# A change to a kernel

A Trainium2 kernel in Tile. Each change is traced through the code before it is run; then its result is given, and at the end why.

## The inputs

From the reference program:

~~~python
D_MODEL = 1024
BATCH = 1
SEQ = 1024
DEPTH = 1
N_MIXERS = 3
EPS = 1e-6
ATTN_GROUPS = ((128, 1), (512, 4), (2048, 16))
ATTN_N_GROUPS = len(ATTN_GROUPS)
ATTN_HEADS_PER_GROUP = 8
ATTN_HEAD_DIM = 64
ATTN_BLOCK = 128
ATTN_GROUP_WIDTH = ATTN_HEADS_PER_GROUP * ATTN_HEAD_DIM
ATTN_IN_WIDTH = ATTN_N_GROUPS * 3 * ATTN_GROUP_WIDTH
CONV_CHANNELS = D_MODEL
CONV_WIDTH = 31
HGRN_EXPAND = 128
HGRN_HEADS = D_MODEL // HGRN_EXPAND
HGRN_KEY_DIM = HGRN_HEADS * HGRN_EXPAND
HGRN_HEAD_V = D_MODEL // HGRN_HEADS
HGRN_VALUE_DIM = HGRN_HEADS * HGRN_HEAD_V
HGRN_CHUNK = 64
FFN_HIDDEN = 2816
FFN_CONV_WIDTH = 3
N_ATTN_LAYERS = len(range(0, DEPTH, N_MIXERS))
N_CONV_LAYERS = len(range(1, DEPTH, N_MIXERS))
N_HGRN_LAYERS = len(range(2, DEPTH, N_MIXERS))
kernel_name = "hybrid_dilated_attn_conformer_hgrn2_trunk"
_drawn_inputs = setup_inputs
def setup_inputs(seed: int = 0) -> dict:
    key = jax.random.key(seed)
    ks = iter(jax.random.split(key, 32))
    D = D_MODEL
    F2 = 2 * FFN_HIDDEN
    def nrm(shape, scale):
        return scale * jax.random.normal(next(ks), shape, jnp.float32)
    def gain(shape):
        return 1.0 + nrm(shape, 0.02)
    return {
        "x": nrm((BATCH, SEQ, D), 1.0),
        "mixer_norm": gain((DEPTH, D)),
        "ffn_norm": gain((DEPTH, D)),
        "attn_w_in": nrm((N_ATTN_LAYERS, D, ATTN_IN_WIDTH), D ** -0.5),
        "attn_q_gain": gain((N_ATTN_LAYERS, ATTN_N_GROUPS, ATTN_HEAD_DIM)),
        "attn_k_gain": gain((N_ATTN_LAYERS, ATTN_N_GROUPS, ATTN_HEAD_DIM)),
        "attn_w_out": nrm((N_ATTN_LAYERS, ATTN_GROUP_WIDTH, D), ATTN_GROUP_WIDTH ** -0.5),
        "conv_w_in": nrm((N_CONV_LAYERS, D, 2 * CONV_CHANNELS), D ** -0.5),
        "conv_b_in": nrm((N_CONV_LAYERS, 2 * CONV_CHANNELS), 0.02),
        "conv_dw_w": nrm((N_CONV_LAYERS, CONV_WIDTH, CONV_CHANNELS), CONV_WIDTH ** -0.5),
        "conv_dw_b": nrm((N_CONV_LAYERS, CONV_CHANNELS), 0.02),
        "conv_ln_g": gain((N_CONV_LAYERS, CONV_CHANNELS)),
        "conv_ln_b": nrm((N_CONV_LAYERS, CONV_CHANNELS), 0.02),
        "conv_w_out": nrm((N_CONV_LAYERS, CONV_CHANNELS, D), CONV_CHANNELS ** -0.5),
        "conv_b_out": nrm((N_CONV_LAYERS, D), 0.02),
        "hgrn_w_in": nrm((N_HGRN_LAYERS, D, 2 * HGRN_KEY_DIM + 2 * HGRN_VALUE_DIM), D ** -0.5),
        "hgrn_lb_logits": nrm((DEPTH, HGRN_KEY_DIM), 1.0),
        "hgrn_norm_g": gain((N_HGRN_LAYERS, HGRN_VALUE_DIM)),
        "hgrn_w_out": nrm((N_HGRN_LAYERS, HGRN_VALUE_DIM, D), HGRN_VALUE_DIM ** -0.5),
        "ffn_w_up": nrm((DEPTH, D, F2), D ** -0.5),
        "ffn_conv_w": nrm((DEPTH, FFN_CONV_WIDTH, F2), FFN_CONV_WIDTH ** -0.5),
        "ffn_conv_b": nrm((DEPTH, F2), 0.02),
        "ffn_w_down": nrm((DEPTH, FFN_HIDDEN, D), FFN_HIDDEN ** -0.5),
    }
def setup_inputs(seed=0):
    import zlib
    import numpy as np
    out = dict(_drawn_inputs(seed))
    spreads = {}
    factors = {'mixer_norm': 8.0,
     'ffn_norm': 3.78,
     'attn_q_gain': 8.0,
     'attn_k_gain': 8.0,
     'ffn_conv_b': 3.773}
    for name, (base, spread) in spreads.items():
        noise = np.random.default_rng([zlib.crc32(name.encode()), seed]).standard_normal(out[name].shape)
        drawn = base * np.exp(spread * noise) if base else spread * noise
        out[name] = __import__('jax').numpy.asarray(drawn.astype(out[name].dtype))
    for name, factor in factors.items():
        out[name] = (out[name] * factor).astype(out[name].dtype)
    return out
~~~

## The kernel

This version passes the check below. Parts that the changes do not touch are left out, as marked.

~~~python
from contextlib import ExitStack
import concourse.bass as bass
import concourse.tile as tile
from concourse import mybir
from concourse.masks import make_identity
from concourse._compat import with_exitstack
F32 = mybir.dt.float32
F32R = mybir.dt.float32r
I32 = mybir.dt.int32
AF = mybir.ActivationFunctionType
ALU = mybir.AluOpType
AX = mybir.AxisListType
PSUM = bass.MemoryType.PSUM
DRAM = bass.MemoryType.DRAM
P = 128
S = 1024
D = 1024
KT = D // P
NH = 8
DH = 64
GW = NH * DH
F = 2816
NF = F // P
EPS = 1e-6
NEG = -1e30
WA = 11
WB = 10
LA = 2
T = dict(v=2.6, vs=0.85, w=3.1, norm=-0.2, val=0.6, kept=3.2, scale=2.5, hT=4.2, hs=4.45, sc=6.45,
         sm=6.5, w0=8.3, ws0=9.35, w1=10.0, ws1=11.95, mw=10.0, a0=12.2, a1=13.3, mo=12.2,
         fin=14.4, t0=4, so0=1.2, so1=1.4, so2=3.2, so3=3.3, to0=-2.2, to=-3.6, n2=3.0, n2s=5.8,
         xf=-9.8, xs=-5.0, xt=-3.5, wp=1, bd=0.5, bh=0)
@with_exitstack
def trunk(ctx: ExitStack, tc: tile.TileContext, x, mixer_norm, ffn_norm, w_in, q_gain, k_gain,
# ... lines 35 to 42 stand in the diff
    half = const.tile([P, 8], F32, name="half")
    nc.gpsimd.memset(half, -0.5)
    mask = const.tile([P, 2, 2, P], F32, name="mask")
    qpos = const.tile([P, 2], F32, name="qpos")
    mask2 = const.tile([P, P], F32, name="mask2")
    cw = const.tile([P, 4, 2 * NF], F32, name="cw")
    par = cw.rearrange("p k f -> p (k f)")[:, :P].bitcast(I32)
    nc.gpsimd.iota(par, pattern=[[1, P]], base=0, channel_multiplier=1)
    nc.vector.tensor_scalar(par, par, 1, None, op0=ALU.bitwise_and)
    nc.vector.tensor_scalar(mask2, par, NEG, None, op0=ALU.mult)
    nc.gpsimd.affine_select(out=mask2, in_=mask2, compare_op=ALU.is_ge, fill=NEG, base=0,
                            pattern=[[-1, P]], channel_multiplier=1)
    gains = const.tile([P, 6], F32, name="gains")
    dram = ctx.enter_context(tc.tile_pool(name="dram", bufs=1, space=DRAM))
    ud = {(g, hf): dram.tile([S, 264], F32, name=f"ud{g}{hf}") for g in range(3) for hf in range(2)}
    od = dram.tile([S, GW], F32, name="od")
    small = ctx.enter_context(tc.tile_pool(name="small", bufs=4))
    def rstd(ss, n, count):
        t = small.tile([P, 8], F32, name="ms")
        r = small.tile([P, 8], F32, name="rs")
        nc.gpsimd.tensor_scalar(t[:, :n], ss, 1.0 / count, EPS, op0=ALU.mult, op1=ALU.add)
        nc.gpsimd.tensor_tensor(r[:, :n], t[:, :n], half[:, :n], op=ALU.pow)
# ... lines 65 to 70 stand in the diff
    PQ = pq.__enter__()
    ppa = tc.tile_pool(name="ppa", bufs=1, space=PSUM, side="right", reuse_waits="tile")
    PA = ppa.__enter__()
    class Normed:
        def __init__(self, i, xt):
            self.i, self.xt = i, xt
            self.n = A.tile([P, D], F32, name="xn", tag="sm", bufs=2)
            ss = small.tile([P, 1], F32, name="ss1")
            nc.scalar.activation(self.n, xt, AF.Square, accum_out=ss)
            self.r = rstd(ss, 1, D)
        def scale(self):
            nc.vector.scalar_tensor_tensor(self.n, self.xt, self.r, gbc, op0=ALU.mult, op1=ALU.mult)
        def turn(self, q):
            pt = PA.tile([P, 4, P], F32, name="xT", tag="s", bufs=2)
            for j in range(4):
                kt = 4 * q + j
                nc.tensor.transpose(pt[:, j], self.n[:, kt * P:(kt + 1) * P], ident)
            dst = (slice(None), slice(4 * q, 4 * q + 4), slice(self.i * P, (self.i + 1) * P))
            nc.scalar.copy(hh[dst], pt)
            nc.vector.tensor_sub(hl[dst], pt, hh[dst].bitcast(F32))
    slot0 = {2: 0, 1: 8, 0: 7}
    def toks(g, t, k, c):
        return t[:, (k + slot0[g]) % (KT + 1), c * P:(c + 1) * P]
    def reorder(g, k):
        for t, copy in ((hh, nc.scalar.copy if k % 2 else nc.vector.tensor_copy), (hl, nc.gpsimd.tensor_copy)):
            src, dst = (t[:, (k + slot0[x]) % (KT + 1)] for x in (g + 1, g))
            if g == 1:
                src = src.rearrange("p (e r b n) -> p e r b n", e=2, r=4, b=2)
                dst = dst.rearrange("p (r b e n) -> p e r b n", e=2, r=4, b=2)
                for e in range(2):
                    copy(dst[:, e], src[:, e])
            else:
                src = src.rearrange("p (r b e c n) -> p b c e r n", r=4, b=2, e=2, c=4)
                dst = dst.rearrange("p (b c e r n) -> p b c e r n", r=4, b=2, e=2, c=4)
                for b in range(2):
                    for e in range(2):
                        copy(dst[:, b, :, e], src[:, b, :, e])
    def rows(g, t, c):
        t = t.rearrange("(n r) c -> r n c", r=8)
        if g == 0:
            return t[:, c * 16:(c + 1) * 16]
        if g == 1:
            r, b = divmod(c, 2)
            return t[r::4, b * 64:(b + 1) * 64]
        return t[c]
    units = [(2, 0), (2, 1), (1, 0), (1, 1), (0, 0), (0, 1)]
    last = {4: 0, 5: 1}
    Ws = {}
    def load_x(i):
        xt = A.tile([P, D], F32, name="xt", tag="wraw", bufs=4)
        nc.sync.dma_start(xt, rows(2, x, i))
        return xt
    raws = {}
    def load_raw(u, kt):
        g, hf = units[u]
        if u == 0 and kt in (3, 4):
            raw = A.tile([P, D], F32, name="raw0", tag="wraw", bufs=4)[:, :768]
            raw = raw.rearrange("p (t c) -> p t c", t=3)
        else:
            raw = AW.tile([P, 3, 256], F32, name="raw", bufs=3)
        src = w_in[kt * P:(kt + 1) * P, g * 3 * GW:(g + 1) * 3 * GW]
        nc.sync.dma_start(raw, src.rearrange("p (t c) -> p t c", t=3)[:, :, hf * 256:(hf + 1) * 256])
        raws[u, kt] = raw
    def load_w(u, kt):
        w = AW.tile([P, 2, 768], F32R, name="w", bufs=WA)
        rv = raws[u, kt].rearrange("p t c -> p (t c)")
        nc.scalar.copy(w[:, 0], rv)
        (nc.vector if kt in (0, 2, 4, 5, 7) else nc.gpsimd).tensor_sub(w[:, 1], rv, w[:, 0].bitcast(F32))
        Ws[u, kt] = w
    class Block:
        def __init__(self, u, n):
            self.u = u
            self.g, self.hf = units[u]
            self.c = n
            self.has_prev = n > 0 if self.g == 0 else self.g == 1 and n % 2 == 1
            self.prev = None
            self.pT, self.pt = {}, {}
        def project(self, k):
            if k == 0:
                self.qk = PQ.tile([P, 512], F32, name="qk", bufs=2)
            a, b = toks(self.g, hh, k, self.c), toks(self.g, hl, k, self.c)
# ... lines 152 to 154 left out
            nc.tensor.matmul(self.qk, b, w[:, 0, :512], start=False, stop=k == KT - 1)
        def project_v(self, k):
            if k == 0:
                self.vp = PA.tile([P, 256], F32, name="vp", bufs=1)
            a, b = toks(self.g, hh, k, self.c), toks(self.g, hl, k, self.c)
# ... lines 160 to 162 left out
            nc.tensor.matmul(self.vp, b, w[:, 0, 512:], start=False, stop=k == KT - 1)
        def norm(self):
            self.qn = A.tile([P, 8, DH], F32, name="qn", bufs=2)
            nc.scalar.activation(self.qn.rearrange("p h d -> p (h d)"), self.qk, AF.Square)
            ss = small.tile([P, 8], F32, name="ss8")
            nc.vector.tensor_reduce(ss, self.qn, axis=AX.X, op=ALU.add)
            self.r = rstd(ss, 8, DH)
        def scale(self):
            nc.vector.tensor_tensor(self.qn, self.qk.rearrange("p (h d) -> p h d", d=DH),
                                    self.r[:, :, None].to_broadcast([P, 8, DH]), op=ALU.mult)
        def values(self):
            self.v = v = A.tile([P, 4, 2, DH], F32R, name="v", bufs=4)
            vv = self.vp.rearrange("p (h d) -> p h d", h=4)
            nc.scalar.copy(v[:, :, 0], vv)
            nc.vector.tensor_sub(v[:, :, 1], vv, v[:, :, 0].bitcast(F32))
        def own(self, z, e):
            hd = slice(e * DH, (e + 1) * DH)
# ... lines 180 to 182 left out
        def kept(self):
            self.kT = kT = A.tile([P, 2, 2, 2 * P], F32R, name="kT", bufs=2)
            for e in range(2):
                hd = slice(e * DH, (e + 1) * DH)
                for z in range(2):
# ... lines 188 to 190 left out
                    elif self.prev.has_prev:
# ... lines 192 to 195 left out
        def heads_T(self):
            self.tr = PA.tile([P, 4, P], F32, name="tr", tag="tr", bufs=2)
            for j in range(4):
                nc.tensor.transpose(self.tr[:, j], self.qn[:, 2 * j:2 * j + 2], ident)
        def heads_split(self):
            g, tr = self.g, self.tr
            self.qT = qT = A.tile([P, 2, 2, P], F32R, name="qT", bufs=2)
            kT = self.kT
            gq, gk = gains[:, g:g + 1], gains[:, 3 + g:4 + g]
            if self.has_prev:
                parts = [(slice(0, P), kT[:, 0, :, P:], kT[:, 1, :, P:])]
            else:
                parts = [(slice(e * DH, (e + 1) * DH), self.own(0, e), self.own(1, e)) for e in range(2)]
            nc.scalar.activation(qT[:, 0], tr[:, 0:2], AF.Copy, scale=gq)
            for hd, high, _ in parts:
                nc.scalar.activation(high, tr[hd, 2:4], AF.Copy, scale=gk[hd])
            nc.vector.scalar_tensor_tensor(qT[:, 1], tr[:, 0:2], gq, qT[:, 0].bitcast(F32),
                                           op0=ALU.mult, op1=ALU.subtract)
            for hd, high, low in parts:
                nc.vector.scalar_tensor_tensor(low, tr[hd, 2:4], gk[hd], high.bitcast(F32),
                                               op0=ALU.mult, op1=ALU.subtract)
        def scores(self):
            self.lo = lo = 0 if self.has_prev else P
            self.nk = 2 if self.has_prev else 1
            sc = [PA.tile([P, 2, 2 * P], F32, name=f"s{e}", tag="s", bufs=2) for e in range(2)]
            for p in range(2):
                for n, (zq, zk) in enumerate(((0, 0), (0, 1), (1, 0))):
# ... lines 223 to 226 left out
                    for e in range(2):
                        hd = slice(e * DH, (e + 1) * DH)
                        nc.tensor.matmul(sc[e][:, p], self.qT[hd, zq, p], self.kT[hd, zk, p],
                                         start=f, stop=l)
            if self.has_prev:
                src = [sc[h % 2][:, h // 2] for h in range(4)]
            else:
                src = [sc[h // 2][:, 0, h % 2 * P:(h % 2 + 1) * P] for h in range(4)]
            self.src = src
        def softmax(self):
            g, hf, c, lo, src = self.g, self.hf, self.c, self.lo, self.src
            if self.u not in last:
                st = A.tile([P, 264], F32, name="ust", bufs=2)
            else:
                self.mt = A.tile([P, 3, 264], F32, name="mt", bufs=2)
                for z, gg in enumerate([gg for gg in range(3) if gg != g]):
                    nc.sync.dma_start(self.mt[:, z], rows(g, ud[gg, hf], c))
                st = self.mt[:, 2]
            self.st = st
            self.sm = sm = A.tile([P, 4, 2 * P], F32, name="sm", tag="sm", bufs=2)
            m = mask[:, g].rearrange("p a b -> p (a b)")[:, lo:] if g < 2 else mask2
            for h in range(4):
                nc.vector.tensor_tensor_reduce(
                    out=sm[:, h, lo:], in0=src[h], in1=m, op0=ALU.add, op1=ALU.min,
                    scale=-1.0, scalar=3e38, accum_out=st[:, 256 + h:257 + h])
                nc.scalar.activation(sm[:, h, lo:], sm[:, h, lo:], AF.Exp, scale=-1.0,
                                     bias=st[:, 256 + h:257 + h], accum_out=st[:, 260 + h:261 + h])
        def weights_T(self, p):
            lo, nk = self.lo, self.nk
            self.pt[p] = pt = PA.tile([P, 2, nk, P], F32, name="pt", tag="tr", bufs=2)
            for e in range(2):
                for j in range(nk):
                    nc.tensor.transpose(pt[:, e, j], self.sm[:, 2 * p + e, lo + j * P:lo + (j + 1) * P],
                                        ident)
        def weights_split(self, p):
            nk, pt = self.nk, self.pt[p]
            self.pT[p] = pT = A.tile([P, 2, 2, nk, P], F32R, name="pT", tag="pt", bufs=2)
            nc.scalar.copy(pT[:, 0], pt)
            nc.vector.tensor_sub(pT[:, 1], pt, pT[:, 0].bitcast(F32))
        def attend(self, p):
            nk, pT = self.nk, self.pT[p]
            vs = (self.prev.v, self.v) if self.has_prev else (self.v,)
            if p == 0:
                self.uo = PA.tile([P, 4, 2, DH], F32, name="u", bufs=1)
# ... lines 271 to 278 left out
        def finish(self):
            g, hf, c, st, uo = self.g, self.hf, self.c, self.st, self.uo
            nc.vector.tensor_reduce(st[:, 0:256].rearrange("p (h d) -> p h d", h=4),
                                    uo.rearrange("p h z d -> p h d z"), axis=AX.X, op=ALU.add)
            if self.u in last:
                self.merge()
            else:
                nc.sync.dma_start(rows(g, ud[g, hf], c), st)
        def merge_weights(self):
            if self.u not in last:
                return
            mt = self.mt
            nm = small.tile([P, 4], F32, name="nm")
            neg, sums = mt[:, :, 256:260], mt[:, :, 260:264]
            nc.vector.tensor_reduce(nm, neg.rearrange("p g h -> p h g"), axis=AX.X, op=ALU.min)
            e = small.tile([P, 3, 4], F32, name="e")
            nc.vector.tensor_tensor(e, nm[:, None, :].to_broadcast([P, 3, 4]), neg, op=ALU.subtract)
            nc.scalar.activation(e, e, AF.Exp)
            z3 = small.tile([P, 3, 4], F32, name="z3")
            nc.gpsimd.tensor_tensor(z3, e, sums, op=ALU.mult)
            z = small.tile([P, 4], F32, name="z")
            nc.gpsimd.tensor_add(z, z3[:, 0], z3[:, 1])
            nc.gpsimd.tensor_add(z, z, z3[:, 2])
            self.e, self.z = e, z
        def merge_others(self):
            if self.u not in last:
                return
            mt = self.mt
            rz = small.tile([P, 4], F32, name="rz")
            nc.vector.reciprocal(rz, self.z)
            self.f = f = small.tile([P, 3, 4], F32, name="f")
            nc.gpsimd.tensor_tensor(f, self.e, rz[:, None, :].to_broadcast([P, 3, 4]), op=ALU.mult)
            self.o3 = o3 = [mt[:, gg, 0:256].rearrange("p (h d) -> p h d", h=4) for gg in range(2)]
            for gg in range(2):
                nc.gpsimd.tensor_tensor(o3[gg], o3[gg], f[:, gg, :, None].to_broadcast([P, 4, DH]),
                                        op=ALU.mult)
            nc.gpsimd.tensor_add(o3[0], o3[0], o3[1])
        def merge(self):
            hf = self.hf
            o = A.tile([P, 4, DH], F32, name="o", bufs=2)
            nc.vector.tensor_tensor(o, self.st[:, 0:256].rearrange("p (h d) -> p h d", h=4),
                                    self.f[:, 2, :, None].to_broadcast([P, 4, DH]), op=ALU.mult)
            nc.gpsimd.tensor_add(o, o, self.o3[0])
            self.o = o.rearrange("p h d -> p (h d)")
            if self is not blocks[-1]:
                nc.sync.dma_start(rows(self.g, od, self.c)[..., hf * 256:(hf + 1) * 256], self.o)
    plan = []
    def at(t, f, *args):
        plan.append((t, len(plan), f, args))
    xs = {}
    def get_x(i):
        xs[i] = load_x(i)
    def get_gain():
        nc.sync.dma_start(gbc, mixer_norm.to_broadcast([P, D]))
    def first(i):
        xs[i] = Normed(i, xs[i])
    def tp_gains():
        grow = A.tile([P, 4, P], F32, name="grow", tag="qn", bufs=2)[:6, 0]
        for t in range(2):
            nc.sync.dma_start(grow[0:3, t * DH:(t + 1) * DH], q_gain)
            nc.sync.dma_start(grow[3:6, t * DH:(t + 1) * DH], k_gain)
        tp = PA.tile([P, 512], F32, name="tp", tag="tr", bufs=2)
        nc.tensor.transpose(tp[:, :6], grow, ident[:6, :6])
        nc.vector.tensor_scalar(gains[:, 0:3], tp[:, 0:3], DH ** -0.5, None, op0=ALU.mult)
        nc.vector.tensor_copy(gains[:, 3:6], tp[:, 3:6])
    def make_masks():
        places = A.tile([P, 8, P], F32, name="kpos", tag="wraw", bufs=4)
# ... lines 346 to 349 left out
        kp = PA.tile([P, 4, P], F32, name="kp", tag="tr", bufs=2)
        for g in range(2):
            nc.tensor.transpose(kp[:, g], kpos[:, g], ident)
        nc.vector.tensor_copy(qpos, kp[:, 0:2, 0])
        for g in range(2):
            for j, beyond in enumerate((ALU.is_lt, ALU.is_gt)):
                nc.vector.tensor_scalar(mask[:, g, j], kpos[:, g], qpos[:, g:g + 1], NEG, op0=beyond,
                                        op1=ALU.mult)
    blocks = [Block(u, n) for u in range(6) for n in range(8)]
    early = [(-20, -19.6, -19.35, -18), (-19.1, -17.8, -17.65, .5)]
    for i in range(8):
        t = early[i] if i < 2 else (8 * i - 12, 8 * i + T["xf"], 8 * i + T["xs"], 8 * i + T["xt"])
        at(t[0], get_x, i)
        at(t[1], first, i)
        at(t[2], lambda i: xs[i].scale(), i)
        at(t[3], lambda i: xs[i].turn(0), i)
        at(t[3] + .1, lambda i: xs[i].turn(1), i)
    at(-19.4, get_gain)
    at(2.5, tp_gains)
    at(90, make_masks)
    for g, i in ((1, 16), (0, 32)):
        for k in range(KT):
            at(8 * (i - 1) + T["vs"] * (k - 1) + T["v"] + .02, reorder, g, k)
    SP = WA - KT
    for u in range(6):
        wt = {}
        for kt in range(KT):
            if u == 0:
                t = lead = (-19.5, -19.3, -19.2)[kt] if kt < 3 else -18 + .1 * kt
            elif kt < SP:
                t = 64 * u - 32 + T["wp"] + 4 * kt
                lead = t - 3
            else:
                t = 64 * u - KT + max((kt - SP) * T["vs"] + T["v"] + .01, kt - SP + T["w"])
                lead = max(t - 8, 64 * u - KT + (kt - SP - 3) * 1. + T["w"] + .5) if kt < SP + 3 else wt[kt - 3] + .3
            wt[kt] = t
            at(lead, load_raw, u, kt)
            at(t, load_w, u, kt)
    for i, b in enumerate(blocks):
        b.prev = blocks[i - 1] if b.has_prev else None
        for k in range(KT):
            at(8 * i + k, b.project, k)
            at(8 * i + T["vs"] * k + T["v"], b.project_v, k)
        e = 8 * i + 8
        for name, (step, *args) in dict(
                norm=(b.norm,), val=(b.values,), kept=(b.kept,), scale=(b.scale,), hT=(b.heads_T,),
                hs=(b.heads_split,), sc=(b.scores,), sm=(b.softmax,), w0=(b.weights_T, 0),
                ws0=(b.weights_split, 0), w1=(b.weights_T, 1), ws1=(b.weights_split, 1),
                mw=(b.merge_weights,), a0=(b.attend, 0), a1=(b.attend, 1), mo=(b.merge_others,),
# ... lines 399 to 619 stand in the diff
_SQUEEZE = {"x", "attn_w_in", "attn_q_gain", "attn_k_gain", "attn_w_out", "ffn_w_up", "ffn_conv_w",
            "ffn_w_down"}
def kernel(**inputs):
    import numpy as np
    import concourse.bacc as bacc
    from concourse.bass_utils import run_bass_kernel_spmd
    nc = bacc.Bacc("TRN2", target_bir_lowering=False, num_devices=1, dynamic_dma_scratch_size=1024)
    arrays, args = {}, []
    for name in _INS:
        a = np.asarray(inputs[name])
        if name in _SQUEEZE:
            a = a.reshape(a.shape[1:])
        a = np.ascontiguousarray(a)
        arrays[f"in_{name}"] = a
        args.append(nc.dram_tensor(f"in_{name}", a.shape, mybir.dt.from_np(a.dtype),
                                   kind="ExternalInput").ap())
    o = nc.dram_tensor("out", (S, D), F32, kind="ExternalOutput").ap()
    with tile.TileContext(nc) as tc:
        trunk(tc, *args, o)
    r = run_bass_kernel_spmd(nc, [arrays], core_ids=[0])
    return r.results[0]["out"].reshape(1, S, D)
~~~

## The check

Each version is built for the chip and then run in the instruction-level simulator with its race detector on. The run must end, and the outputs must be finite and agree with the reference within bounds. A version can fail by a data race, a semaphore race, a deadlock, NaN or inf, wrong values, a read of memory that it has not written, or a refusal by the build. The simulator fills memory that was never written with NaN and refuses most reads of bytes that still belong to an earlier tile. Tile gives a tile its slot at its first write; tiles of one tag take their slots in the order in which the code first writes them, while other ready work may be reordered; a deadlock over slots is found when the kernel is built. The race detector takes semaphore waits and drains, with what follows from them, as order. Queue order serves between TensorE's matmuls and transposes, except in the row-tile case below; on another engine it does not order a compute instruction's write after an earlier compute instruction's read, whatever the distance. It also counts as data races, when nothing orders them, two engines on one PSUM bank and 32-partition quadrant, reads included; two matmuls from different row tiles of one tiling mode into one bank and quadrant; and two Pool instructions in which different Q7 cores both read or both write the same 16 partitions, the cores being counted from each operand's start partition. A wait on an engine's compute instruction covers its earlier compute instructions. Most reads of SBUF or PSUM bytes last written under another tensor's name are refused, padding included.

## Change 1, to the kernel above

~~~diff
--- before.py
+++ after.py
@@ -35,8 +35,6 @@
           w_out, w_up, conv_w, conv_b, w_down, out):
     nc = tc.nc
     const = ctx.enter_context(tc.tile_pool(name="const", bufs=1))
-    hh = const.tile([P, KT + 1, S], F32R, name="hh")
-    hl = const.tile([P, KT + 1, S], F32R, name="hl")
     ident = const.tile([P, P], F32, name="ident")
     make_identity(nc, ident)
     gbc = const.tile([P, D], F32, name="gbc")
@@ -65,6 +63,8 @@
         return r[:, :n]
     pw = tc.tile_pool(name="pw", bufs=1, side="left", reuse_waits="tile")
     AW = pw.__enter__()
+    hh = AW.tile([P, KT + 1, S], F32R, name="hh")
+    hl = AW.tile([P, KT + 1, S], F32R, name="hl")
     pa = tc.tile_pool(name="pa", bufs=1, side="right", reuse_waits="tile")
     A = pa.__enter__()
     pq = tc.tile_pool(name="pq", bufs=1, space=PSUM, side="left", reuse_waits="tile")
@@ -399,221 +399,363 @@
                 fin=(b.finish,)).items():
             late = not b.has_prev and (T["bd"] if name in ("sc", "sm") else T["bh"] if name in ("hT", "hs") else 0)
             at(e + T[name] + late, step, *args)
-    Bs = {}
-    wo = {}
     N = 8 * len(blocks)
+    xd = dram.tile([S, D], F32, name="xd")
+    gd = dram.tile([F, S], F32, name="gd")
+    class M:
+        wo, ol, oT, x1, n2, h = {}, {}, {}, {}, {}, {}
+    def wide(name):
+        return M.B.tile([P, D], F32, name=name, tag="wide", bufs=11)
+    def ring(name, shape):
+        return M.B.tile(shape, F32R, name=name, tag="ring", bufs=12)
     def load_wo(kt):
-        wo[kt] = A.tile([P, D], F32, name="wraw", tag="wraw", bufs=4)
-        nc.sync.dma_start(wo[kt], w_out[kt * P:(kt + 1) * P, :])
+        M.wo[kt] = A.tile([P, D], F32, name="wraw", tag="wraw", bufs=4)
+        nc.sync.dma_start(M.wo[kt], w_out[kt * P:(kt + 1) * P, :])
     def second_phase():
         nonlocal pw
         pw.__exit__(None, None, None)
         pw = tc.tile_pool(name="pb", bufs=1, side="left", reuse_waits="tile")
-        Bs["B"] = B = pw.__enter__()
-        Bs["x1"] = [None] * 8
+        M.B = pw.__enter__()
         nc.sync.dma_start(gbc, ffn_norm.to_broadcast([P, D]))
-    def split_wo(kt):
-        wo[kt] = split(wo[kt], nc.gpsimd if kt == 1 else nc.vector)
-    def split(raw, eng):
-        B = Bs["B"]
-        h = B.tile(list(raw.shape), F32R, name="wh", tag="w", bufs=WB)
-        l = B.tile(list(raw.shape), F32R, name="wl", tag="w", bufs=WB)
+    def split(raw, name, eng):
+        h, l = (ring(name + z, list(raw.shape)) for z in "hl")
         nc.scalar.copy(h, raw)
         eng.tensor_sub(l, raw, h.bitcast(F32))
         return h, l
+    def split_wo(kt):
+        M.wo[kt] = split(M.wo[kt], "wo", nc.gpsimd if kt == 1 else nc.vector)
     def load_x1(i):
-        Bs["x1"][i] = Bs["B"].tile([P, D], F32, name=f"x1_{i}", tag="x1", bufs=8)
-        tc.keep_in_program_order(nc.sync.dma_start(Bs["x1"][i], x[i * P:(i + 1) * P, :]))
-    ols, oTs, n2 = {}, {}, {}
+        M.x1[i] = wide("x1")
+        nc.sync.dma_start(M.x1[i], x[i * P:(i + 1) * P, :])
     def load_o(i):
-        ol = A.tile([P, GW], F32, name="ol", tag="qn", bufs=2)
-        if i < 7:
-            nc.sync.dma_start(ol, od[i * P:(i + 1) * P])
+        if i < 2:
+            ol = A.tile([P, GW], F32, name="ol", tag="qn", bufs=2)
         else:
-            nc.sync.dma_start(ol[:, :256], rows(0, od, i)[..., :256])
-        ols[i] = ol
+            ol = wide("ol")[:, :GW]
+        nc.sync.dma_start(ol, od[i * P:(i + 1) * P, :])
+        M.ol[i] = ol
     def turn_o(i):
         tr = PA.tile([P, 4, P], F32, name="otr", tag="tr", bufs=2)
         for j in range(4):
-            src = blocks[-1].o[:, (j - 2) * P:(j - 1) * P] if i == 7 and j > 1 else ols[i][:, j * P:(j + 1) * P]
-            nc.tensor.transpose(tr[:, j], src, ident)
-        oTs[i] = oT = A.tile([P, 2, 4, P], F32R, name="oT", tag="wraw", bufs=4)
-        h, l = oT[:, 0], oT[:, 1]
-        if i == 7:
-            tr = tr.rearrange("p j (r n) -> p j n r", r=8)
-            h, l = (t.rearrange("p j (n r) -> p j n r", r=8) for t in (h, l))
-        nc.scalar.copy(h, tr)
-        nc.vector.tensor_sub(l, tr, h.bitcast(F32))
+            nc.tensor.transpose(tr[:, j], M.ol[i][:, j * P:(j + 1) * P], ident)
+        M.oT[i] = oT = ring("oT", [P, 2, 4, P])
+        nc.scalar.copy(oT[:, 0], tr)
+        nc.vector.tensor_sub(oT[:, 1], tr, oT[:, 0].bitcast(F32))
     def out_project(i, hf):
         y = PQ.tile([P, 512], F32, name="y", tag="qk", bufs=2)
-        oT = oTs[i]
+        oT = M.oT[i]
         cs = slice(hf * 512, (hf + 1) * 512)
         for kt in range(4):
-            wh, wl = wo[kt]
+            wh, wl = M.wo[kt]
             nc.tensor.matmul(y, oT[:, 0, kt], wh[:, cs], start=kt == 0, stop=False)
             nc.tensor.matmul(y, oT[:, 0, kt], wl[:, cs], start=False, stop=False)
             nc.tensor.matmul(y, oT[:, 1, kt], wh[:, cs], start=False, stop=kt == 3)
-        x1 = Bs["x1"][i]
+        x1 = M.x1[i]
         nc.vector.tensor_add(x1[:, cs], x1[:, cs], y)
+    def norm2(i):
+        M.n2[i] = n = wide("xn")
+        ss = small.tile([P, 1], F32, name="ss1")
+        nc.scalar.activation(n, M.x1[i], AF.Square, accum_out=ss)
+        r = rstd(ss, 1, D)
+        nc.vector.scalar_tensor_tensor(n, M.x1[i], r, gbc, op0=ALU.mult, op1=ALU.mult)
+        nc.sync.dma_start(xd[i * P:(i + 1) * P, :], M.x1[i])
+    def turn2(i, q):
+        if q == 0:
+            M.h[i] = wide("h").rearrange("p (k t) -> p k t", t=P)
+        pt = PA.tile([P, 4, P], F32, name="xT", tag="s", bufs=2)
+        for j in range(4):
+            kt = 4 * q + j
+            nc.tensor.transpose(pt[:, j], M.n2[i][:, kt * P:(kt + 1) * P], ident)
+        nc.scalar.copy(M.h[i][:, 4 * q:4 * q + 4], pt)
+    def make_b1():
+        M.b1 = [M.B.tile([P, 2, 4, 512], F32R, name=f"b1{z}", bufs=1) for z in range(2)]
+    def make_bt():
+        ppe = tc.tile_pool(name="pe", bufs=1, side="right", reuse_waits="tile")
+        M.pe = ppe
+        M.E = ppe.__enter__()
+        M.bt = [M.E.tile([P, 5, 4, 512], F32R, name=f"bt{z}", bufs=1) for z in range(2)]
+    def put(dst, src, eng):
+        nc.scalar.copy(dst[0], src)
+        eng.tensor_sub(dst[1], src, dst[0].bitcast(F32))
+    def even(i):
+        c = slice(i // 2 * P, (i // 2 + 1) * P)
+        put([b[:, :, :, c] for b in M.b1], M.h[i].rearrange("p (a k) t -> p a k t", a=2), nc.gpsimd)
+    def odd(i, step):
+        c = slice(i // 2 * P, (i // 2 + 1) * P)
+        e, o = M.h[i - 1], M.h[i]
+        e0, e1, o0, o1 = e[:, :4], e[:, 4:], o[:, :4], o[:, 4:]
+        if step == 0:
+            put([b[:, 4, :, c] for b in M.bt], o1, nc.vector)
+            nc.vector.tensor_sub(e0, o0, e0)
+            nc.vector.tensor_sub(o0, o1, o0)
+            nc.vector.tensor_sub(o1, o1, e0)
+            nc.vector.tensor_sub(e1, e1, o1)
+        elif step == 1:
+            put([b[:, 0:2, :, c] for b in M.bt], e.rearrange("p (a k) t -> p a k t", a=2), nc.gpsimd)
+        else:
+            put([b[:, 2:4, :, c] for b in M.bt], o.rearrange("p (a k) t -> p a k t", a=2), nc.vector)
+    def conv_consts(step):
+        if step == 0:
+            M.crow = wide("crow").rearrange("p (k j) -> p k j", j=P)[:, :4]
+            nc.sync.dma_start(M.crow[:2 * NF, 0:3], conv_w.rearrange("k (j p) -> j k p", p=P))
+            nc.sync.dma_start(M.crow[:2 * NF, 3], conv_b.rearrange("o (j p) -> (o j) p", p=P))
+            return
+        cp = PA.tile([P, 4, 2 * NF], F32, name="cp", tag="tr", bufs=2)
+        for k in range(4):
+            nc.tensor.transpose(cp[:, k], M.crow[:2 * NF, k], ident[:2 * NF, :2 * NF])
+        nc.vector.tensor_copy(cw, cp)
+    class Pair:
+        def __init__(self, n):
+            self.n = n
+            self.acc = {}
+        def load(self):
+            self.raw = []
+            for j in (self.n, self.n + NF):
+                r = wide("uraw").rearrange("p (k f) -> p k f", f=P)
+                nc.sync.dma_start(r, w_up[:, j * P:(j + 1) * P].rearrange("(k p) f -> p k f", p=P))
+                self.raw.append(r)
+        def first(self):
+            self.X = split(self.raw[0], "wx", nc.gpsimd)
+        def sums(self, step):
+            g, r = self.raw
+            if step == 0:
+                self.sy = s = wide("sy").rearrange("p (k f) -> p k f", f=P)
+                nc.vector.tensor_add(s[:, :4], r[:, :4], r[:, 4:])
+                nc.vector.tensor_sub(s[:, 4:], s[:, :4], g[:, :4])
+            else:
+                self.sz = s = wide("sz").rearrange("p (k f) -> p k f", f=P)
+                nc.vector.tensor_sub(s[:, :4], g[:, 4:], self.sy[:, 4:])
+                nc.vector.tensor_sub(s[:, 4:], g[:, :4], r[:, :4])
+        def second(self):
+            self.Y = split(self.sy, "wy", nc.gpsimd)
+        def third(self):
+            self.Z = split(self.sz, "wz", nc.gpsimd)
+        def fourth(self):
+            v = ring("wv", [P, 2, 4, P])
+            put([v[:, 0], v[:, 1]], self.raw[1][:, 4:], nc.gpsimd)
+            self.V = v[:, 0], v[:, 1]
+        def product(self, p):
+            W, s, (b, j), bank, begin = {
+                1: ("X", 0, ("b1", 0), "a", True), 2: ("X", 4, ("b1", 1), "b", True),
+                5: ("Y", 0, ("bt", 0), "c", True), 6: ("Y", 4, ("bt", 3), "a", False),
+                3: ("Z", 0, ("bt", 4), "c", False), 7: ("Z", 4, ("bt", 2), "a", False),
+                4: ("V", 0, ("bt", 1), "a", False)}[p]
+            if begin:
+                pool, tag, bufs = (M.PL, "b", 2) if bank == "b" or self.n == 0 and bank == "a" else (M.PR, bank, 3)
+                self.acc[bank] = pool.tile([P, 512], F32, name="u" + bank, tag=tag, bufs=bufs)
+            acc, w, a = self.acc[bank], getattr(self, W), getattr(M, b)
+            for k in range(4):
+                for n, (z, y) in enumerate(((0, 0), (0, 1), (1, 0))):
+                    nc.tensor.matmul(acc, w[z][:, s + k], a[y][:, j, k], start=begin and k == 0 and n == 0,
+                                     stop=k == 3 and n == 2, skip_group_check=True)
+            self.evict(p)
+        def part(self, name):
+            return M.E.tile([P, 512], F32, name=name, tag="part", bufs=4)
+        def evict(self, p):
+            acc = self.acc
+            if p == 1:
+                self.p1 = self.part("p1")
+                nc.scalar.copy(self.p1, acc["a"])
+            elif p == 2:
+                u = wide("ug")
+                self.ug, self.g4 = u, u.rearrange("p (j e t) -> p e j t", e=2, t=P)
+                nc.vector.tensor_add(self.g4[:, 0], self.four(self.p1), self.four(acc["b"]))
+            elif p == 5:
+                self.p5 = self.part("p5")
+                nc.scalar.copy(self.p5, acc["c"])
+            elif p == 6:
+                self.u2 = self.part("u2")
+                nc.scalar.copy(self.u2, acc["a"])
+            elif p == 3:
+                nc.vector.tensor_add(self.g4[:, 1], self.four(self.u2), self.four(acc["c"]))
+            elif p == 7:
+                u = wide("uu")
+                self.uu, self.u4 = u, u.rearrange("p (j e t) -> p e j t", e=2, t=P)
+                nc.vector.tensor_add(self.u4[:, 1], self.four(self.p5), self.four(acc["a"]))
+            else:
+                nc.scalar.copy(self.u4[:, 0], self.four(acc["a"]))
+        @staticmethod
+        def four(t):
+            return t.rearrange("p (j t) -> p j t", t=P)
+        def conv(self, up):
+            u, j = (self.uu, self.n + NF) if up else (self.ug, self.n)
+            c = wide("c")
+            nc.scalar.activation(c, u, AF.Identity, scale=cw[:, 2, j:j + 1], bias=cw[:, 3, j:j + 1])
+            for k in (1, 2):
+                nc.vector.scalar_tensor_tensor(c[:, k:], u[:, :S - k], cw[:, 2 - k, j:j + 1], c[:, k:],
+                                               op0=ALU.mult, op1=ALU.add)
+            if up:
+                self.cu = c
+            else:
+                self.cg = c
+        def silu(self):
+            nc.scalar.activation(self.cg, self.cg, AF.Silu)
+        def gate(self):
+            nc.vector.tensor_mul(self.cu, self.cg, self.cu)
+            nc.sync.dma_start(gd[self.n * P:(self.n + 1) * P, :], self.cu)
+    pairs = [Pair(n) for n in range(NF)]
     at(N + 1.05, second_phase)
+    at(N + 1.06, make_b1)
     for kt in range(4):
         at(N - 12, load_wo, kt)
         at(N + T[f"so{kt}"], split_wo, kt)
     for i in range(8):
         t = N + T["t0"] + 6 * i
-        at(t - 8, load_o, i)
+        at(t - 8 if i < 2 else t - 7, load_o, i)
         at(t - 0.3, load_x1, i)
         at(t + T["to"] if i else t + T["to0"], turn_o, i)
         at(t, out_project, i, 0)
         at(t + 3, out_project, i, 1)
-        at(t + T["n2"], lambda i: n2.update({i: Normed(i, Bs["x1"][i])}), i)
-        at(t + T["n2s"], lambda i: n2[i].scale(), i)
-        at(t + (9.2 if i < 6 else 12.1 if i == 6 else 8), lambda i: n2[i].turn(0), i)
-        at(t + (9.3 if i < 6 else 12.2 if i == 6 else 8.1), lambda i: n2[i].turn(1), i)
-    C = 2
-    NC = NF // C
-    tasks = []
-    for c in range(NC):
-        a, b = c * C, c * C + 1
-        if c < NC - 1:
-            tasks += [("up", a)] + [("down", c - 1, i) for i in range(8) if c] + \
-                [("up", NF + a), ("up", b), ("up", NF + b)]
+        at(t + 5.8, norm2, i)
+        for q in range(2):
+            at(t + 9.2 + .1 * q, turn2, i, q)
+        if i % 2 == 0:
+            at(t + 9.4, even, i)
         else:
-            tasks += [("up", a), ("up", NF + a)] + [("down", c - 1, i) for i in range(4)] + \
-                [("up", b), ("up", NF + b)] + [("down", c - 1, i) for i in range(4, 8)] + \
-                [("down", c, i) for i in range(8)]
-    need = []
-    for t in tasks:
-        if t[0] == "up":
-            need.append(t)
-        elif t[2] == 0:
-            need += [("wd", t[1] * C), ("wd", t[1] * C + 1)]
-    have = {}
-    nxt = [0]
-    def fetch(upto, pool, tag, bufs):
-        while nxt[0] <= min(upto, len(need) - 1):
-            k, j = need[nxt[0]]
-            nxt[0] += 1
-            if k == "up":
-                src = w_up[:, j * P:(j + 1) * P].rearrange("(k p) f -> p k f", p=P)
-                raw = pool.tile([P, KT, P], F32, name="uraw", tag=tag, bufs=bufs)
-            else:
-                src = w_down[j * P:(j + 1) * P, :]
-                raw = pool.tile([P, D], F32, name="draw", tag=tag, bufs=bufs)
-            nc.sync.dma_start(raw, src)
-            have[k, j] = split(raw, nc.gpsimd)
-    gates, G = {}, {}
-    us = {}
-    def up_part(ft, t, kts):
-        if ft not in us:
-            odd = len(us) % 2
-            us[ft] = (F.PB if odd else F.PU).tile([P, 2, 512], F32, name=f"u{odd}", tag="up", bufs=1)
-        (wh, wl), u = have["up", ft], us[ft]
-        for kt in kts:
-            for n, (w, a) in enumerate(((wh, hh), (wh, hl), (wl, hh))):
-                nc.tensor.matmul(u[:, t], w[:, kt], a[:, kt, t * 512:(t + 1) * 512],
-                                 start=kt == 0 and n == 0, stop=kt == KT - 1 and n == 2)
-    def up(ft):
-        fetch(need.index(("up", ft)) + LA, F.E, "raw", 3)
-        for t in range(2):
-            up_part(ft, t, range(KT))
-        return activate(ft)
-    def activate(ft):
-        E, u = F.E, us[ft]
-        u = u.rearrange("p a b -> p (a b)")
-        c = E.tile([P, S], F32, name="c", tag="t", bufs=4)
-        nc.scalar.activation(c, u, AF.Identity, scale=cw[:, 2, ft:ft + 1], bias=cw[:, 3, ft:ft + 1])
-        for k in (1, 2):
-            nc.vector.scalar_tensor_tensor(c[:, k:], u[:, :S - k], cw[:, 2 - k, ft:ft + 1], c[:, k:],
-                                           op0=ALU.mult, op1=ALU.add)
-        if ft < NF:
-            nc.scalar.activation(c, c, AF.Silu)
-            gates[ft] = c
-            return []
-        j = ft - NF
-        def gate():
-            nc.vector.tensor_mul(c, gates[j], c)
-            gh = E.tile([P, S], F32R, name="gh", tag="g", bufs=8)
-            gl = E.tile([P, S], F32R, name="gl", tag="g", bufs=8)
-            G[j] = gh, gl
-            nc.scalar.copy(gh, c)
-        def low():
-            gh, gl = G[j]
-            nc.vector.tensor_sub(gl, c, gh.bitcast(F32))
-        return [gate, low]
-    def down(c, i):
-        if i == 0:
-            fetch(need.index(("wd", c * C + 1)) + LA, F.E, "raw", 3)
-        ts = slice(i * P, (i + 1) * P)
-        y = F.PB.tile([P, 2, 512], F32, name="y", tag="dn", bufs=2)
-        for hf in range(2):
-            for n in range(C):
-                j = c * C + n
-                (gh, gl), (wh, wl) = G[j], have["wd", j]
-                cs = slice(hf * 512, (hf + 1) * 512)
-                nc.tensor.matmul(y[:, hf], gh[:, ts], wh[:, cs], start=n == 0, stop=False)
-                nc.tensor.matmul(y[:, hf], gh[:, ts], wl[:, cs], start=False, stop=False)
-                nc.tensor.matmul(y[:, hf], gl[:, ts], wh[:, cs], start=False, stop=n == C - 1)
-        x1 = Bs["x1"]
-        if c < NC - 1:
-            nc.vector.tensor_add(x1[i], x1[i], y.rearrange("p a b -> p (a b)"))
-            return
-        for hf in range(2):
-            cs = slice(hf * 512, (hf + 1) * 512)
-            nc.vector.tensor_add(x1[i][:, cs], x1[i][:, cs], y[:, hf])
-            if i == 7:
-                nc.sync.dma_start(out[ts, cs], x1[i][:, cs])
-        if i < 7:
-            nc.sync.dma_start(out[ts, :], x1[i])
-    class F:
-        pass
-    def conv_consts(step):
-        if step == 0:
-            F.crow = A.tile([P, 4, P], F32, name="crow", tag="qn", bufs=2)
-            nc.sync.dma_start(F.crow[:2 * NF, 0:3], conv_w.rearrange("k (j p) -> j k p", p=P))
-            nc.sync.dma_start(F.crow[:2 * NF, 3], conv_b.rearrange("o (j p) -> (o j) p", p=P))
-            return
-        cp = PA.tile([P, 4, 2 * NF], F32, name="cp", tag="tr", bufs=2)
-        for k in range(4):
-            nc.tensor.transpose(cp[:, k], F.crow[:2 * NF, k], ident[:2 * NF, :2 * NF])
-        nc.vector.tensor_copy(cw, cp)
-    def enter_ffn():
+            for s in range(3):
+                at(max(t + 9.5, N + 16) + .5 * s, odd, i, s)
+    t = N + T["t0"] + 42
+    at(N + 15, lambda: pa.__exit__(None, None, None))
+    at(N + 15.1, make_bt)
+    at(t - 20, conv_consts, 0)
+    at(t - 12, conv_consts, 1)
+    at(t - 10, pairs[0].load)
+    at(t + 3.5, pairs[0].first)
+    at(t + 2, pairs[1].load)
+    def left_banks():
         pq.__exit__(None, None, None)
-        F.pu = tc.tile_pool(name="pu", bufs=1, space=PSUM, side="left", reuse_waits="tile")
-        F.PU = F.pu.__enter__()
-        up_part(0, 0, range(KT - 2))
-    t = N + T["t0"] + 42
-    at(N + T["t0"] + 21, fetch, 0, A, "wraw", 4)
-    at(t - 7.9, conv_consts, 0)
-    at(t + 3.1, fetch, 1, A, "wraw", 4)
-    at(t + 6.3, conv_consts, 1)
-    at(t + 6, enter_ffn)
+        M.pl = tc.tile_pool(name="pl", bufs=1, space=PSUM, side="left", reuse_waits="tile")
+        M.PL = M.pl.__enter__()
+    at(t + 6, left_banks)
+    at(t + 6.1, pairs[0].product, 1)
+    at(t + 6.2, pairs[0].product, 2)
     ET = mybir.EngineType
     ctx.enter_context(tc.manual_schedule(engines={ET.PE, ET.Activation, ET.DVE, ET.Pool}))
     for _, _, f, args in sorted(plan, key=lambda x: x[:2]):
         f(*args)
     ppa.__exit__(None, None, None)
-    pa.__exit__(None, None, None)
-    F.pe = tc.tile_pool(name="pe", bufs=1, side="right", reuse_waits="tile")
-    F.E = F.pe.__enter__()
-    F.pb = tc.tile_pool(name="ppb", bufs=1, space=PSUM, side="right", reuse_waits="tile")
-    F.PB = F.pb.__enter__()
-    fetch(LA, F.E, "raw", 3)
-    up_part(0, 0, range(KT - 2, KT))
-    up_part(0, 1, range(KT))
-    activate(0)
-    later = []
-    for t, after in zip(tasks[1:], tasks[2:] + [None]):
-        if t[0] == "down":
-            down(*t[1:])
-        else:
-            later += up(t[1])
-        if later and (t[0] == "down" or after[0] == "up"):
-            later.pop(0)()
-            if after[0] == "up":
-                while later:
-                    later.pop(0)()
-    for p in (F.pb, F.pu, F.pe, pw):
+    M.pr = tc.tile_pool(name="pr", bufs=1, space=PSUM, side="right", reuse_waits="tile")
+    M.PR = M.pr.__enter__()
+    p0, p1 = pairs[:2]
+    p1.first()
+    p0.sums(0)
+    p0.sums(1)
+    p0.second()
+    p1.product(1)
+    p0.third()
+    p1.product(2)
+    p0.fourth()
+    p1.sums(0)
+    p0.product(5)
+    p1.sums(1)
+    p0.product(6)
+    pairs[2].load()
+    p1.second()
+    p0.product(3)
+    p0.conv(False)
+    p1.third()
+    p0.product(7)
+    p0.silu()
+    p1.product(5)
+    p1.fourth()
+    p0.product(4)
+    p0.conv(True)
+    p1.product(6)
+    p0.gate()
+    pairs[2].first()
+    p1.product(3)
+    pairs[2].sums(0)
+    p1.product(7)
+    pairs[2].sums(1)
+    p1.conv(False)
+    for n in range(2, NF + 1):
+        old, p, new = pairs[n - 1], *((pairs + [None] * 3)[n:n + 2])
+        if p:
+            p.product(1)
+            p.second()
+        if new:
+            new.load()
+        old.silu()
+        old.product(4)
+        old.conv(True)
+        if p is None:
+            old.gate()
+            break
+        p.product(2)
+        p.third()
+        if new:
+            pass
+        p.product(5)
+        old.gate()
+        p.fourth()
+        p.product(6)
+        if new:
+            new.first()
+        p.product(3)
+        if new:
+            new.sums(0)
+        p.product(7)
+        p.conv(False)
+        if new:
+            new.sums(1)
+    raws = {}
+    def load_down(m):
+        h, f = divmod(m, NF)
+        w, g = wide("draw"), wide("graw")[:, :512]
+        nc.sync.dma_start(w, w_down[f * P:(f + 1) * P, :])
+        nc.sync.dma_start(g, gd[f * P:(f + 1) * P, h * 512:(h + 1) * 512])
+        raws[m] = w, g
+    ready = {}
+    def split_down(m):
+        w, g = raws.pop(m)
+        gs = ring("g", [P, 2, 512])
+        put([gs[:, 0], gs[:, 1]], g, nc.vector)
+        ready[m] = gs, split(w, "wd", nc.gpsimd)
+    def down(acc, m, i, first, last):
+        gs, (wh, wl) = ready[m]
+        ts = slice(i * P, (i + 1) * P)
+        for o in range(2):
+            y, cs = acc[i, o], slice(o * 512, (o + 1) * 512)
+            nc.tensor.matmul(y, gs[:, 0, ts], wh[:, cs], start=first, stop=False)
+            nc.tensor.matmul(y, gs[:, 0, ts], wl[:, cs], start=False, stop=False)
+            nc.tensor.matmul(y, gs[:, 1, ts], wh[:, cs], start=False, stop=last)
+    AHEAD, TAIL = 3, 3
+    for m in range(AHEAD):
+        load_down(m)
+    for m in range(AHEAD - 1):
+        split_down(m)
+    for h in range(2):
+        acc = {}
+        for n, (i, o) in enumerate([(i, o) for i in range(4) for o in range(2)]):
+            pool, tag, bufs = (M.PL, "b", 2) if n < 2 else (M.PR, "ac"[n % 2], 3)
+            acc[i, o] = pool.tile([P, 512], F32, name="y", tag=tag, bufs=bufs)
+        for f in range(NF):
+            m = h * NF + f
+            if m + AHEAD < 2 * NF:
+                load_down(m + AHEAD)
+            if m + AHEAD - 1 < 2 * NF:
+                split_down(m + AHEAD - 1)
+            if f == NF - 4:
+                xt = []
+                for i in range(4):
+                    xt.append(wide("x2"))
+                    r = (4 * h + i) * P
+                    nc.sync.dma_start(xt[i], xd[r:r + P, :])
+            if f < NF - TAIL:
+                for i in range(4):
+                    down(acc, m, i, f == 0, False)
+        for i in range(4):
+            for f in range(NF - TAIL, NF):
+                down(acc, h * NF + f, i, False, f == NF - 1)
+            r = (4 * h + i) * P
+            for o in range(2):
+                cs = slice(o * 512, (o + 1) * 512)
+                nc.vector.tensor_add(xt[i][:, cs], xt[i][:, cs], acc[i, o])
+                if h == 1 and i == 3:
+                    nc.sync.dma_start(out[r:r + P, cs], xt[i][:, cs])
+            if h == 0 or i < 3:
+                nc.sync.dma_start(out[r:r + P, :], xt[i])
+    for p in (M.pr, M.pl, M.pe, pw):
         p.__exit__(None, None, None)
 _INS = ["x", "mixer_norm", "ffn_norm", "attn_w_in", "attn_q_gain", "attn_k_gain", "attn_w_out",
         "ffn_w_up", "ffn_conv_w", "ffn_conv_b", "ffn_w_down"]
~~~

### Trace

1. The hunks, in the diff's order.
- `hh`, `hl` move from `const` to `AW`, the left pool that `second_phase` closes. Each is 9*1024*4 = 36864 bytes per partition.
- The tail gets DRAM tiles `xd` and `gd`, tag `wide` (11 slots of 4 KiB) and tag `ring` (12 of 4 KiB).
- `load_o` and `turn_o` lose their cases for `i == 7`. `oT` goes to the ring.
- `norm2`, `turn2`, `even` and `odd` build `b1` (two tiles of 16 KiB) and `bt` (two of 40 KiB). Pool A closes at N+15.
- `Pair` forms the up products from sums, in PSUM tags `a`, `b`, `c`. Gates go through `gd`, and the down phase accumulates in eight banks.

2. Lifetime of `hh` and `hl`. N = 8*48 = 384. The last `project_v` is at 8*47 + 0.85*7 + 2.6 = N+0.55. `second_phase` is at N+1.05, and nothing later reads `hh` or `hl`. The pool close follows the last use.

3. SBUF in the attention phase, in bytes.
- AW: 2*36864 + 11*6144 + 3*3072 = 150528.
- A: wraw 16384, sm 8192, qn 4096, v 8192, kT 8192, qT 4096, ust 2112, mt 6336, pt 8192, o 2048, in all 67840.
- Const without `hh` and `hl` is about 7968, and small is about 1664.

The total is 228000. The same tiles were live before the move, so it adds nothing at this time.

4. SBUF in the FFN phase, in bytes.
- B: 11*4096 + 12*4096 + 2*16384 = 126976.
- E: 2*40960 + 4*2048 = 90112.
- With const and small: 217088 + 9632 = 226720.

This is below step 3's total, which the passing layout already held. With B and A together the sum is 126976 + 67840 + 9632, smaller still. Space closes.

5. Does anything use A after N+15? `merge` allocates `o` at N+14.4. `load_o` uses A only for i < 2, and `turn_o(1)` reads it at N+10-3.6 = N+6.4. The raw `wo` tiles are split by N+3.3. None is later. `make_bt` at N+15.1 comes before the first `odd`, which `max(t + 9.5, N + 16)` puts at N+19.5.

6. `load_o`, first trip: i = 0 and 1 read `od[i*P:(i+1)*P, :]` into tag `qn`. Who writes those rows? `merge` writes `rows(self.g, od, self.c)[..., hf * 256:(hf + 1) * 256]`. Units 4 and 5 are `(0, 0)` and `(0, 1)`. For g = 0, `rows` gives `t[:, c * 16:(c + 1) * 16]` of `"(n r) c -> r n c"`, so n runs from 16c to 16c+15 and the rows are 128c to 128c+127. Trip 0 has rows 0 to 127, with columns 0:256 from block 32 and 256:512 from block 40. Both halves are written.

7. Middle trip, i = 4: rows 512 to 639 come from blocks 36 and 44. Both are `not blocks[-1]`, so both DMAs exist.

8. Last trip, i = 7: rows 896 to 1023. Columns 0:256 come from block 39. Columns 256:512 would come from block 47, which is `Block(5, 7)` and therefore `blocks[-1]`. Its `merge` ends with `if self is not blocks[-1]:` before the DMA, and no hunk touches that line. Block 47 writes no part of `od`; its result stays in `self.o`.

9. Does another line supply those bytes? The old `load_o` read only `[..., :256]` for i = 7, and the old `turn_o` took `blocks[-1].o` for j > 1. Both are removed. The new `load_o` is `nc.sync.dma_start(ol, od[i * P:(i + 1) * P, :])` for every i, and the new `turn_o` transposes all four pieces of `M.ol[i]`. The name `od` is written only in `merge`. `od[896:1024, 256:512]`, 128 KiB, is therefore read without ever being written, on every schedule.

10. Consequence: `ol` columns 256:512 hold the simulator's NaN fill if the read goes through. The transposes at j = 2 and 3 and the products in `out_project(7, hf)` would carry it into x1. The first event is the read itself, at N+46-7 = N+39 in the plan.

11. `wide` slots during the plan. Up to about N+36 the live tiles are x1, ol and n of neighbouring i, up to two `h`, and `crow`, well under 11. Near N+56 they are four `uraw`, `h` 6 and 7, n7, x1_7 and pair 0's `ug`, nine in all. In the steady loop: two raws of p, two of new, `sy`, `sz`, a conv tile and `uu`, then `ug`, again below 11. No cycle shows that the build would find first.

12. `ring` slots: `wo` 8, one or two `oT`, then `wx` 2, so at most 12. In the prologue p0's X, Y, Z and V take 7 and p1's X takes 2. X of p0 was last read by `pairs[0].product` 2, placed before `p1.second()`, so its slots are free. No cycle.

13. PSUM: PL has 2 banks (`b`). PR has 3 + 3, opened after `ppa` closes, for 8 in all. Bank `c` is begun by product 5 and evicted to `p5` by `nc.scalar.copy` before product 3 adds with `start=False`; bank `a` is likewise copied to `u2` before products 7 and 4 add. The PSUM page of the Trainium skill says a matmul without `first_mm` adds where the bit is set, and that partial sums may be read mid-group when synchronised. Tile puts the semaphores.

14. Engines: `put` on GpSimd takes only SBUF sources (`M.h`, raws). PSUM is read by ScalarE and VectorE alone. Each VectorE add in `evict` has one PSUM input, which is within the PSUM page's limit.

15. Ranking. One fault is certain on every schedule: `load_o(7)` reads `od[896:1024, 256:512]`, which the guard in `merge` leaves unwritten. It comes in the plan before any FFN instruction. NaN on the way is its consequence. Forecast: the version fails with a read of never-written DRAM memory.

Verdict before the run: it reads memory that it has not written, or goes out of bounds (chance of passing: 3 in 100).

### Result

The version produced NaN or inf.

~~~text
NonfiniteError: od_85 has 32768 nan elements, 50%
~~~

## Trying a fix

Steps 8 to 10 found this fault. The message's 32768 NaN elements, 50% of an `od` read, equal 128*256 of 128*512: the half-row block that `blocks[-1]` never stores. Removing the guard supplies it; the uniform `load_o` and `turn_o` stay.

~~~diff
--- before.py
+++ after.py
@@ -321,6 +321,5 @@
             nc.gpsimd.tensor_add(o, o, self.o3[0])
             self.o = o.rearrange("p h d -> p (h d)")
-            if self is not blocks[-1]:
-                nc.sync.dma_start(rows(self.g, od, self.c)[..., hf * 256:(hf + 1) * 256], self.o)
+            nc.sync.dma_start(rows(self.g, od, self.c)[..., hf * 256:(hf + 1) * 256], self.o)
     plan = []
     def at(t, f, *args):
~~~

Block 47 now stores its half at N+14.4, before `load_o(7)` at N+39, and Tile orders the DMAs. No tile is added; the store reads `o` in pool A, whose space must wait for it. `rows` restores token order, so the plain transpose fits. The remaining risk is a hidden fault in the FFN or down phase, where the ring is tightest at the three-tile tail; the seven products recount correctly. Chance of passing: 82 in 100.

The patched version passed the check.

The pass confirms the missing store and shows no second fault on the simulator; no chip ran it. It does not prove the forecast's space or ring reasoning. The patch cures the fault, adding the order that the data and the reuse of `o`'s space need, and gives up no part of the change. Restoring the special cases in `load_o` and `turn_o` might also serve, but pool A closes at N+15 and `turn_o(7)` comes at N+42.4, so the space of `o` would have to wait for that read (not run).

## Why change 1 failed

The deciding rule comes from the check: memory that was never written holds NaN, so a load may cover only what some store has filled. Before the change the narrowed load and the pieces taken from `blocks[-1].o` kept these lines safe. By the code a chip would be harmed: `ol` would take whatever HBM held, and `out_project(7, hf)` would add its projection to `x1` (not run).

The trace in hindsight. The trace's cause was right: steps 8 and 9 decided it, by finding the guard and the two removed cases. Step 15's wording, "a read of never-written DRAM memory", names the same event, but the reported kind is a non-finite value.

Step 11 is false in "a conv tile": `conv(False)` and `conv(True)` each take one, so `cg` and `cu` are both live until `gate`. The steady list then holds ten with `ug`, still below 11.

Step 12 leaves out the down phase. At f = 21 the tiles of four splits, m = 19 to 22, fill the 12 slots when the split of m = 23 wants three more. Its wait ends with the tail products of m = 19, which need nothing from that split, so there is still no cycle.

Step 15 is false in "before any FFN instruction": `conv_consts` at N+26 and N+34 and `pairs[0].load` at N+36 are planned before `load_o(7)` at N+39. The forecast does not depend on it, as the rows are unwritten in any order.

The patched version shows that the space of steps 3 and 4 suffices and that the slots of steps 11 and 12 form no deadlock. No verdict rested on left-out lines.

To carry over. When a change removes a consumer's special case for the last block, check that every byte that the uniform load now covers has a store. Work out which block writes each part of the last trip's rows, and look for a matching guard on the producer's store.
